# A change to a kernel

A Trainium2 kernel in raw Bass. Each change is traced through the code before it is run; then its result is given, and at the end why.

## The inputs

From the reference program:

~~~python
D_MODEL = 1024
BATCH = 1
SEQ = 1024
DEPTH = 2
N_MIXERS = 3
POOL_WINDOWS = (2, 4, 8, 16)
POOL_GROUPS = len(POOL_WINDOWS)
POOL_GROUP_DIM = D_MODEL // POOL_GROUPS
SGU_CHUNK = 128
SGU_WIDTH = D_MODEL
SGU_HEAD_DIM = 128
SGU_HEADS = SGU_WIDTH // SGU_HEAD_DIM
MLA_HEADS = 16
MLA_Q_LORA = 256
MLA_KV_LORA = 128
MLA_NOPE = 128
MLA_ROPE = 64
MLA_V = 128
ROPE_THETA = 10000.0
Q_BLOCK = 128
D_FF = 4 * D_MODEL
RMS_EPS = 1e-6
LN_EPS = 1e-5
MAX_POS_OFFSET = 4096
N_POOL_LAYERS = len(range(0, DEPTH, N_MIXERS))
N_SGU_LAYERS = len(range(1, DEPTH, N_MIXERS))
N_MLA_LAYERS = len(range(2, DEPTH, N_MIXERS))
DEPTH_2 = 1
GRID_W = 64
HEAD_DIM = 64
D_MIX = D_MODEL
A_HEADS = 8
A_KV_HEADS = 2
B_HEADS = 8
A_WIDTH = A_HEADS * HEAD_DIM
A_KV_WIDTH = A_KV_HEADS * HEAD_DIM
B_WIDTH = B_HEADS * HEAD_DIM
SPLITS = (A_WIDTH, A_KV_WIDTH, A_KV_WIDTH, A_WIDTH, B_WIDTH, B_WIDTH, B_WIDTH, B_WIDTH)
D_IN = sum(SPLITS)
AXIS_DIM = HEAD_DIM // 2
ROPE_PAIRS = AXIS_DIM // 2
def setup_inputs(seed=0):
    out = dict(first_inputs(seed))
    for name, value in second_inputs(seed + 1).items():
        if name != "x":
            out[name + "_2"] = value
    return out
def setup_inputs(seed=0):
    import zlib
    import numpy as np
    out = dict(_drawn_inputs(seed))
    spreads = {}
    factors = {'sgu_ln_g': 4.222,
     'sgu_ln_b': 8.0,
     'sgu_b_s': 2.808,
     'norm_gain_2': 8.0,
     'q_norm_a_2': 8.0,
     'k_norm_a_2': 8.0,
     'na_rpb_2': 35.89,
     'final_norm_gain_2': 7.776}
    for name, (base, spread) in spreads.items():
        noise = np.random.default_rng([zlib.crc32(name.encode()), seed]).standard_normal(out[name].shape)
        drawn = base * np.exp(spread * noise) if base else spread * noise
        out[name] = __import__('jax').numpy.asarray(drawn.astype(out[name].dtype))
    for name, factor in factors.items():
        out[name] = (out[name] * factor).astype(out[name].dtype)
    return out
~~~

## The kernel

This version passes the check below. Parts that the changes do not touch are left out, as marked.

~~~python
import concourse.bass as bass
import numpy as np
from concourse import mybir
F32 = mybir.dt.float32
F32R = mybir.dt.float32r
ALU = mybir.AluOpType
ACT = mybir.ActivationFunctionType
AX_X = mybir.AxisListType.X
P = 128
S = 1024
D = 1024
KT = D // P
NH = 2
H = S // NH
# ... lines 15 to 21 left out
A_BANKS, D_BANKS = 2, 4
# ... lines 23 to 43 left out
    first = [min(max(r - NKH // 2, 0), ROWS - NKH) for r in (2 * qt, 2 * qt + 1)]
# ... lines 45 to 63 left out
    def add(self, **more):
        for name, k in more.items():
            self.n[name] += k
# ... lines 67 to 71 left out
    def loads(self, n, first=0, ahead=0):
# ... lines 73 to 89 left out
def build(nc, x_in, cols_in, const_in, ada_w, pool_w, sgu_in, sgu_ws, sgu_bs, sgu_out, w1, w2,
# ... lines 91 to 110 left out
    both = sb("both", [P, 4])
# ... lines 112 to 125 left out
    TA = sb("TA", [P, 2, H])
    TB = sb("TB", [P, 2, H])
    SQ = sb("SQ", [P, 2, H])
    NB = sb("NB", [P, 4, H], at=t_at)
    SUM = sb("SUM", [P, H])
    acc_at = top[0] = t_at + 16 * S
    acc = sb("acc", [P, D])
    SUM2 = sb("SUM2", [P, H], at=m_at)
    Vhi = sb("Vhi", [P, 2, KT, P], F32R, at=t_at)
    Vlo = sb("Vlo", [P, 2, KT, P], F32R, at=t_at + 4 * 2 * S)
    ws = sb("ws", [P, KT, P], at=acc_at)
    bs = sb("bs", [P, KT, P])
    WShi = sb("WShi", [P, 2, P], F32R)
    WSlo = sb("WSlo", [P, 2, P], F32R)
    V = sb("V", [P, KT, D], at=m_at)
    bstat = sb("bstat", [P, KT, 2, 6], at=t_at)
    mv = sb("mv", [P, KT, 2])
    vstd = sb("vstd", [P, KT])
    vrs = sb("vrs", [P, KT])
    PW = sb("PW", [P, UNIT], at=m_at + 32 * S)
    PO = sb("PO", [P, KT, S], at=h_at + 4 * KT * S)
    XSQ = sb("XSQ", [P, 4, S], at=t_at)
    PAD = 16
    PH = sb("PH", [P, 2, PAD + S], at=m_at + 4 * H)
    PS = sb("PS", [P, 2, PAD + S], at=m_at + 4 * H + 8 * (PAD + S))
    PG = sb("PG", [P, KT, S], at=h_at)
    PF = sb("PF", [P, 16], at=m_at + 4 * H + 24 * (PAD + S) )
    acc2 = sb("acc2", [P, D], at=m_at + 28 * S)
    w_at = m_at + 32 * S
    rows = sb("rows", [1, 2, D], at=w_at + 4 * UNIT)
    row2 = sb("row2", [1, 1, D], at=w_at + 12 * UNIT + 4 * D)
    window = sb("window", [P, 4])
    shift = sb("shift", [P, KT])
    QX = nc.dram_tensor("q_heads", (2, 16, HD, S), F32).ap()
    KX = nc.dram_tensor("k_heads", (2, 12, HD, S), F32).ap()
    VX = nc.dram_tensor("v_heads", (12, S, 2, HD), F32).ap()
    NF, NI = 14 * GRID, 9 * GRID
    BX = nc.dram_tensor("position_bias", (8, P, NF + NI), F32).ap()
    OH = sb("OH", [P, SLOTS, H], F32R, at=m_at)
    OL = sb("OL", [P, SLOTS, H], F32R, at=m_at + 4 * SLOTS * H)
    copies = [sb(f"TA{i}", [P, H], at=x_at + at * S) for i, at in enumerate((20, 22, 24, 30, 12))]
    squared = [sb(f"TB{i}", [P, H], at=t_at + at * S) for i, at in enumerate((4, 6, 10, 12))]
    rope = sb("rope", [P, 2, S], at=acc_at)
    QN = sb("QN", [P, 2, H], at=x_at + 8 * S)
    RT = sb("RT", [P, 2, H], at=x_at + 12 * S)
    COS = sb("COS", [P, 2, H], at=t_at)
    RF = sb("RF", [P, 2, H], at=x_at + 16 * S)
    HR = sb("HR", [P, 2, 8])
    HX = sb("HX", [P, 4, P], at=t_at + 8 * S)
    VF = sb("VF", [P, NH, H], at=x_at + 26 * S)
    qg8 = sb("qg8", [P, 2])
    QS = sb("QS", [P, 2, S], F32R, at=m_at)
    KH = sb("KH", [P, 2, S], F32R, at=m_at + 8 * S)
    KL = sb("KL", [P, 2, S], F32R, at=m_at + 16 * S)
    VT = sb("VT", [P, 2, QT, P], F32R, at=m_at + 24 * S)
    spare = 1 - LAST_SLOT
    bias = (sb("bias0", [P, NF + NI], at=w_at + 4 * UNIT * spare), sb("bias1", [P, NF + NI], at=w_at + 4 * UNIT * (2 + spare)))
    mask = sb("mask", [P, NF + NI], at=acc_at + 9 * S // 2)
    W4hi = sb("W4hi", [P, 2, UNIT], F32R, at=m_at)
    W4lo = sb("W4lo", [P, 2, UNIT], F32R, at=m_at + 8 * UNIT)
    SC = sb("biased", [P, 2, NI], at=t_at + 8 * S)
    PE_ = sb("probs", [P, 2, S], at=t_at)
    neg_max = sb("neg_max", [P, 4])
    top_score = sb("top_score", [P, 2])
    den = sb("den", [P, 4])
    rden = sb("rden", [P, 4])
    PTh = sb("PTh", [P, 2, QT, H], F32R, at=h_at)
    PTl = sb("PTl", [P, 2, QT, H], F32R, at=h_at + 4 * KT * S)
    OT = sb("OT", [P, 2, H], at=acc_at - 7 * S // 2)
    OS = sb("OS", [P, 2, H], at=acc_at + S // 2)
    x_saved = nc.dram_tensor("x_saved", (D, S), F32).ap()
    PS_ALL = nc.alloc_psum_tensor("banks", [P, 8, H], F32)
    A, Dn, B6, B7 = PS_ALL[:, 0:2, :], PS_ALL[:, 2:6, :], PS_ALL[:, 6, :], PS_ALL[:, 7, :]
    SB_, TP, OB = PS_ALL[:, 0:4, :], PS_ALL[:, 4:6, :], PS_ALL[:, 6:8, :]
    def col(name):
        a, b = COLS[name]
        return cols[:, a:b]
    def con(name):
        a, b = CONST[name]
        return const[:, a:b]
# ... lines 206 to 214 stand in the diff
        return stats(hf)[:, 0:8].rearrange("p (t v) -> p v t", v=2)[:, v, :]
    def tile(order, i):
        return (i // KT, i % KT) if order == "down" else (i % 4 // 2, 2 * (i // 4) + i % 2)
    def sums(order, hf):
        return SUM if order == "down" or hf == 0 else SUM2
    def adds(order, i):
        return sum(1 <= tile(order, n)[1] < summed(order) for n in range(i + 1))
    def summed(order):
        return KT - 2 if order == "pooled" else KT - 1
    def pooled_bank(n):
        return PS_ALL[:, (2, 3, 4, 5, 7, 6, 1, 2, 3, 4, 5, 7, 2, 3, 4, 5)[n], :]
    def complete(order, hf):
        return KT * (hf + 1) if order == "down" else 14 + 2 * hf
    def pooled_tile(n):
        return KT - 2 - n // 2 * 2 + n % 2
    def mod_columns(cc):
        return Dn[:, 0, cc * KT:cc * KT + KT] if cc < 2 else A[:, 0, cc * KT:cc * KT + KT]
    def row_bank(cc, h):
        return PS_ALL[0:1, (2, 4, 0)[cc] + h, :]
    def last_weights(c):
        if c < 2:
            slot = LAST_SLOT if c == 0 else 1 - LAST_SLOT
            return Whi[:, slot, :], Wlo[:, slot, :]
        return W4hi[:, c - 2, :], W4lo[:, c - 2, :]
    def head_bank(r):
        return PS_ALL[:, (0, 3, 4, 5)[r] if r < 4 else r % A_BANKS, :]
    def chain_steps(r, middle=False):
        if middle:
            return {5: (2,), 6: (4,)}.get(r, ())
        return {0: (), 1: (), 2: (), 3: (0,), 4: (1,), 5: (3,), 6: (5,)}.get(r, (r - 1,))
    def half_of(r):
        return r % 4 // 2 if r < 8 else r - 8
    sem = nc.alloc_semaphore
    cols_loaded, const_loaded = sem("cols_loaded"), sem("const_loaded")
    x_loaded = [sem(f"x_loaded{k}") for k in range(KT)]
    stage_in = [sem(f"stage_filled{i}") for i in range(STAGES)]
    unit_done = sem("unit_done")
    w_hi = sem("weight_hi")
    a_ready, a_free = sem("a_ready"), sem("a_free")
    d_ready, d_free = sem("d_ready"), sem("d_free")
    tb_ready = sem("tb_ready")
    ta_ready = sem("ta_ready")
    hi_done, lo_done = sem("hi_done"), sem("lo_done")
    sq_done, sum_done, stat_done = sem("square_done"), sem("sum_done"), sem("stat_done")
    g_sq_ready = sem("g_sq_ready")
    std_ready, both_ready, std1_ready = sem("std_ready"), sem("both_ready"), sem("std1_ready")
    x_rescaled = sem("x_rescaled")
    r1_own, r1_ready = sem("r1_own"), sem("r1_ready")
    rstd_own, rstd_ready = sem("rstd_own"), sem("rstd_ready")
    x_sum, x_std, x_rstd = sem("x_sum"), sem("x_std"), sem("x_rstd")
    row_ready, row_copied = sem("row_ready"), sem("row_copied")
    x_paired, x_spread = sem("x_paired"), sem("x_spread")
    own_window, shift_ready = sem("own_window"), sem("shift_ready")
    pooled_g = sem("pooled_scaled")
    pool_w_loaded = sem("pool_w_loaded")
    ada_half, ada_sum, mod_done = sem("ada_half"), sem("ada_sum"), sem("mod_done")
    dve_own, c_ready, set_ready = sem("dve_own"), sem("c_ready"), sem("set_ready")
    gain_ready = sem("gain_ready")
    ws_loaded, ws_masked, bs_ready = sem("ws_loaded"), sem("ws_masked"), sem("bs_ready")
    x_stored, x_back, x_back_first = sem("x_stored"), sem("x_back"), sem("x_back_first")
    x_home = [sem(f"x_home{hf}") for hf in range(NH)]
    bs_own, row_sum = sem("bs_own"), sem("row_sum")
    v_std, v_norm = sem("v_std"), sem("v_norm")
    mixed_own = sem("mixed_own")
    x_scaled = sem("x_scaled")
    slot_stored = [sem(f"slot_stored{i}") for i in range(SLOTS)]
    out_hi, out_lo = sem("slot_hi"), sem("slot_lo")
    rope_loaded, bias_built = sem("rope_loaded"), sem("bias_built")
    head_copied, ss_ready, sd_done = sem("head_copied"), sem("head_sums"), sem("head_std")
    hx_own, hx_done, hs_ready, cos_done = sem("hx_own"), sem("hx_done"), sem("hs_ready"), sem("cos_done")
    qn_done, rot_ready, rf_done = sem("head_normed"), sem("head_rotated"), sem("roped")
    qk_loaded = [sem(f"qk_loaded{i}") for i in range(2)]
    v_loaded = [sem(f"v_loaded{i}") for i in range(2)]
    bias_loaded = [sem(f"bias_loaded{i}") for i in range(2)]
    bias_masked, mask_loaded, bias_added = sem("bias_masked"), sem("mask_loaded"), sem("bias_added")
    s_ready, max_done, exp_done = sem("s_ready"), sem("max_done"), sem("exp_done")
    rd_done, probs_scaled = sem("rd_done"), sem("probs_scaled")
    sums_seen = sem("sums_seen")
    pad_zeroed, window_zeroed = sem("pad_zeroed"), sem("window_zeroed")
    t_ready, th_done, tl_done = sem("t_ready"), sem("th_done"), sem("tl_done")
# ... lines 295 to 322 left out
    def walk(eng, parts):
        do = {**dict.fromkeys(STEPS, nothing), **parts}
        T = Tally()
# ... lines 326 to 351 left out
        def norm(which, order="down"):
            do["norm"](T, which, order)
            count_norm(which == 4, order)
# ... lines 355 to 362 left out
        T.add(q=KT)
        do["pool"](T)
        T.add(u=21, ada=8, mod=4, w=2, c=1, b=16, g=1, d=16)
# ... lines 366 to 407 left out
        T.add(sp=1)
# ... lines 409 to 411 left out
        T.add(a=1)
        split(src_values(1, 0))
        do["values"](T, 0, range(1, 8))
        T.add(a=7)
        split(src_values(1, 1))
        do["values"](T, 1, range(5))
        T.add(a=5)
        split(src_in(sgu_in, 0))
        do["values"](T, 1, range(5, 8))
        T.add(a=3, c=4)
# ... lines 422 to 432 left out
        T.add(h=2 * KT)
# ... lines 434 to 441 left out
        T.add(sp=1)
        norm(4)
        ahead = [src_in(w_in2, c) for c in range(1, 13)] + [src_in(w_out2, c) for c in range(4)]
        for T.lead in range(2):
            do["ahead"](T, ahead[T.lead])
        T.lead = 2
# ... lines 448 to 452 left out
        T.add(c=-1)
        do["v_a"](T)
        T.add(a=2, c=1)
        step("silu", nxt(3), dict(a=4), 0)
        stores("vals", 0, P, P)
        T.add(d=8, o=8, ol=8)
# ... lines 459 to 486 left out
        T.add(x=2 * KT, d=16, h=2 * KT)
# ... lines 488 to 490 left out
    def load_head(eng, T, kind, i, e, what, ahead=0):
# ... lines 492 to 517 left out
    with block:
# ... lines 519 to 790 left out
        def _(act):
# ... lines 792 to 825 left out
            def norm_hi(T, which, n):
                hf, k = n // KT, n % KT
                shift = 0.0 if which == 4 else mod[:, which // 2, (which % 2) * 3 * KT + k:(which % 2) * 3 * KT + k + 1]
# ... lines 829 to 883 left out
            def norm(T, which, order):
                if order != "down":
                    deviation(T, order, 0)
                else:
                    norm_hi(T, which, 2)
                deviation(T, order, 1, which == 4)
                for n in range(3 if order == "down" else 0, 2 * KT):
                    norm_hi(T, which, n)
# ... lines 892 to 997 left out
            def head_std(r):
                if r >= 0:
                    act.wait_ge(ss_ready, r + 1)
                    reach(act, hx_own, r - 1)
                    nc.scalar.activation(HR[:, r % 2, :], Dn[:, 0, 0:8], ACT.Sqrt, scale=1.0 / HD,
# ... lines 1003 to 1007 left out
            def plain(T, what, head):
                for i in range(4):
                    slot = slot_for(T, i)
                    act.wait_ge(d_ready, T("d", i + 1))
                    nc.scalar.activation(OH[:, slot, :], Dn[:, i, :], ACT.Copy,
# ... lines 1013 to 1020 left out
            def vals(T, head, at, n, tokens=range(QT)):
                for i in tokens:
                    slot = slot_for(T, i)
                    act.wait_ge(d_ready, T("d", i + 1))
                    nc.scalar.activation(OH[:, slot, 0:n], Dn[:, i % 4, 0:n], ACT.Copy).then_inc(out_hi, 1)
# ... lines 1026 to 1081 left out
        def _(dve):
# ... lines 1083 to 1122 left out
            def make_gain(T, which):
                if which == 4:
# ... lines 1125 to 1130 left out
                l, sc = which // 2, (which % 2) * 3 * KT + KT
                dve.wait_ge(mod_done, T("mod"))
                nc.vector.scalar_tensor_tensor(out=gain[:, which, :], in0=mod[:, l, sc:sc + KT], scalar=1.0,
                                               in1=col(("mix_g", "mlp_g")[which % 2] + str(l)), op0=ALU.add,
# ... lines 1135 to 1237 left out
            def norm_scaled(T, which, n):
# ... lines 1239 to 1243 left out
                nc.vector.scalar_tensor_tensor(out=NB[:, n % 4, :], in0=X[:, k, half(hf)],
                                               scalar=gain[:, which, k:k + 1], in1=(B7, Dn[:, 0, :])[hf],
                                               op0=ALU.mult, op1=ALU.mult).then_inc(tb_ready, 1)
            def norm_lo(T, which, n):
                hf, k = n // KT, n % KT
                shift = 0.0 if which == 4 else mod[:, which // 2, (which % 2) * 3 * KT + k:(which % 2) * 3 * KT + k + 1]
# ... lines 1250 to 1262 left out
            def norm(T, which, order):
                begun = 3 if order == "down" else 0
                if not begun:
                    make_gain(T, which)
                    invert(T, 0)
                for n in range(begun, 2 * KT + 2):
                    if n == begun + 2:
                        invert(T, 1, which == 4)
                    if n < 2 * KT:
                        norm_scaled(T, which, n)
                    if n >= 2:
                        norm_lo(T, which, n - 2)
# ... lines 1275 to 1278 left out
            def add_to_x(T, gate, then, split_at=()):
                for hf in range(NH):
                    for k in range(KT):
# ... lines 1282 to 1287 left out
                        nc.vector.scalar_tensor_tensor(out=X[:, k, half(hf)], in0=Dn[:, i % D_BANKS, :],
# ... lines 1289 to 1326 left out
            def mix(T, j):
                for h in range(2):
                    head = 2 * j + h
                    for hf in range(NH):
# ... lines 1331 to 1334 left out
                        bank = Dn[:, i % D_BANKS, :]
# ... lines 1336 to 1369 left out
            def last(T):
                for i in range(2 * KT):
# ... lines 1372 to 1381 left out
                    nc.vector.tensor_tensor(X[:, k, half(hf)], Dn[:, i % D_BANKS, :], X[:, k, half(hf)],
# ... lines 1383 to 1391 left out
            def scaled(T, n):
# ... lines 1393 to 1395 left out
                nc.vector.scalar_tensor_tensor(out=X[:, k, half(hf)], in0=X[:, k, half(hf)],
                                               scalar=col("final2")[:, k:k + 1], in1=(B7, Dn[:, 0, :])[hf],
                                               op0=ALU.mult, op1=ALU.mult).then_inc(x_scaled, 1)
            def project(T, j, gate, first, then=None):
# ... lines 1400 to 1403 left out
                for i in range(4):
                    hf, k = i // 2, FT * j + i % 2
                    dve.wait_ge(d_ready, T("d", i + 1))
                    nc.vector.scalar_tensor_tensor(out=X[:, k, half(hf)], in0=Dn[:, i, :], scalar=gate[:, k:k + 1],
# ... lines 1408 to 1457 left out
            def plain(T, what, head):
                for i in range(4):
                    slot = (T.n["o"] + i) % SLOTS
                    dve.wait_ge(out_hi, T("o", i + 1))
                    nc.vector.scalar_tensor_tensor(out=OL[:, slot, :], in0=Dn[:, i, :],
# ... lines 1463 to 1469 left out
            def vals(T, head, at, n):
                for i in range(QT):
                    slot = (T.n["o"] + i) % SLOTS
                    dve.wait_ge(out_hi, T("o", i + 1))
                    nc.vector.tensor_tensor(OL[:, slot, 0:n], Dn[:, i % 4, 0:n], OH[:, slot, 0:n].bitcast(F32),
# ... lines 1475 to 1547 left out
        def _(pe):
# ... lines 1549 to 1581 left out
                stat(T, hf, SQ[:, i % 2, :], False, True)
            def both_stats(T, i):
                hf, k = tile("down", i)
                pe.wait_ge(sq_done, T("q", i + 1))
                pe.wait_ge(g_sq_ready, 2)
                stat(T, hf, SQ[:, i % 2, :], k == 0, k == KT - 1, g_sq[:, k, :])
            def spread(T, hf, bank):
                pe.wait_ge(rstd_own, T("n", hf + 1))
                if T.n["n"] == 0:
                    pe.wait_ge(const_loaded, 16)
                along_columns(bank).then_inc(rstd_ready, 1)
            def along_columns(bank, values=rstd):
                for t in range(4):
                    ins = nc.tensor.matmul(bank[:, t * P:(t + 1) * P], values[:, t:t + 1].broadcast_to([P, P]),
                                           con("ident"), start=True, stop=True)
                return ins
            def completed(T, i, then):
                if i == 2:
                    reach(pe, mod_done, T("mod"))
                    reach(pe, std_ready, T("n"))
                if then == 4 and i >= 2:
                    both_stats(T, i - 2)
                elif i == 9:
                    first_seven(T, "down", 0)
                elif i == 10:
                    eighth(T, "down", 0)
                if i == 12:
                    reach(pe, tb_ready, T("b"))
                    spread(T, 0, B7)
            def ada_rows(u):
                cc, q = u // 4, u % 4
                if u == 0:
                    pe.wait_ge(c_ready, 1)
                if u == 8:
                    pe.wait_ge(x_std, 2)
                pe.wait_ge(stage_in[u % STAGES], 16 * (u // STAGES + 1))
                for k in range(2):
                    for h in range(2):
                        ins = nc.tensor.matmul(row_bank(cc, h), c_act[:, 2 * q + k:2 * q + k + 1],
                                               stage[:, u % STAGES, k * D + h * H:k * D + (h + 1) * H],
                                               start=q + k == 0, stop=q + k == 4)
                        if q == 3 and k == 1 and h == 0:
                            ins.then_inc(row_ready, 1)
                ins.then_inc(unit_done, 1)
            def turn_rows(cc):
                pe.wait_ge(row_copied, 2 * cc + 2)
                row = rows[0:1, cc] if cc < 2 else row2[0:1, 0]
                for j in range(KT):
                    ins = nc.tensor.matmul(mod_columns(cc)[:, j:j + 1], row[:, j * P:(j + 1) * P], ones[0:1, 0:1],
                                           start=True, stop=True)
                return ins
            def opening(T):
                for m in range(4):
                    pe.wait_ge(x_paired, m + 1)
                    for hf in range(NH):
                        for t in range(4):
                            at = hf * H + t * P
                            ins = nc.tensor.matmul(stats(hf)[:, t:t + 1], XSQ[:, 2 * m % 4, at:at + P], ones[:, 0:1],
                                                   start=m == t == 0, stop=m == t == 3)
                        ins.then_inc(x_sum, 1)
                pe.wait_ge(const_loaded, 16)
                for hf, bank in enumerate((B7, B6)):
                    pe.wait_ge(x_rstd, hf + 1)
                    for t in range(4):
                        ins = nc.tensor.matmul(bank[:, t * P:(t + 1) * P], std1[:, hf, t:t + 1].broadcast_to([P, P]),
                                               con("ident"), start=True, stop=True)
                    ins.then_inc(x_spread, 1)
                for u in range(9):
                    ada_rows(u)
                turn_rows(0)
                turn_rows(1).then_inc(ada_sum, 1)
            def norm(T, which, order):
                if which == 4:
                    both_stats(T, 14)
                    both_stats(T, 15)
                elif order == "pooled":
                    pooled_stats(T, 1)
                else:
                    first_seven(T, order, 1)
                    eighth(T, order, 1)
# ... lines 1662 to 1669 stand in the diff
                    hf, d, n = i // 2, i % 2, 4 * j + i
                    reach(pe, d_free, n - 6 if n < 12 else n - 4)
                    if n == 4:
                        pe.wait_ge(tb_ready, 2 * KT)
                    for kk in range(2):
                        pe.wait_ge(pooled_g, 2 * j + kk + 1)
                        w = (2 * g + kk) * 2 * P + d * P
                        ins = nc.tensor.matmul(pooled_bank(n), PW[:, w:w + P], PG[:, 2 * g + kk, half(hf)],
                                               start=kk == 0, stop=kk == 1)
                    ins.then_inc(d_ready, 1)
            def pooled_stats(T, hf):
                pe.wait_ge(sum_done, T("s", adds("pooled", 9 + 2 * hf)))
                stat(T, hf, sums("pooled", hf), True, False)
                for i in (12 + 2 * hf, 13 + 2 * hf):
                    pe.wait_ge(sq_done, T("q", i + 1))
                    stat(T, hf, SQ[:, i % 2, :], False, i % 2 == 1)
            def pool(T):
                for u in (9, 10, 11):
                    ada_rows(u)
                pe.wait_ge(pool_w_loaded, 16)
                pe.wait_ge(mod_done, 1)
                pool_group(T, 0)
                turn_rows(2).then_inc(ada_sum, 1)
                pool_group(T, 1)
                T.add(u=16, mod=2)
                mods(T, 0, 3)
                T.add(u=-16, mod=-2)
                pool_group(T, 2)
                pool_group(T, 3)
                T.add(u=20, mod=3)
                mods(T, 0, 4, acc2)
                T.add(u=-20, mod=-3)
                pooled_stats(T, 0)
            def up(T, par, first=False):
                pe.wait_ge(unit_done, T("uc"))
                for hf in range(NH):
                    if first:
                        for k in range(KT):
# ... lines 1708 to 1713 stand in the diff
                        for k in range(KT):
                            tile_of_up(T, hf, f, k, False)
            def tile_of_up(T, hf, f, k, first):
                ins = product(up_bank(hf * FT + f, first), weights(T, k * UC + f * P),
                              (Hhi[:, k, half(hf)], Hlo[:, k, half(hf)]), k == 0, k == KT - 1)
                if k == KT - 1:
                    ins.then_inc(a_ready, 1)
            def down(T, gate, par, ahead, then=None):
                pe.wait_ge(unit_done, T("uc"))
                for hf in range(NH):
                    for k in range(KT):
                        i = hf * KT + k
                        reach(pe, d_free, T("d", i - D_BANKS + 1))
                        for f in range(FT):
                            if i == 0:
                                pe.wait_ge(lo_done, T("h", -ahead))
                            ins = product(Dn[:, i % D_BANKS, :], weights(T, f * D + k * P),
                                          (Mhi[:, par, f, half(hf)], Mlo[:, par, f, half(hf)]), f == 0, f == FT - 1)
                        ins.then_inc(d_ready, 1)
                        if then is not None:
                            completed(T, i, then)
            def spatial(T):
                pe.wait_ge(ws_masked, KT)
                pe.wait_ge(a_free, T("a", -8))
                for g, bank in enumerate((B6, B7)):
                    ins = nc.tensor.matmul(bank, ones[:], ws[:, 4 * g:4 * g + 4, :], start=True, stop=True)
                ins.then_inc(row_sum, 1)
            def values(T, c, tokens):
                if tokens[0] > 0:
                    return
                a0 = T.n["c"] % 2
                if c == 0:
                    pe.wait_ge(unit_done, T("u", -1))
                    value_part(T, 0, 0, range(4), a0, True)
                    value_part(T, 0, 0, range(4, 8), a0)
                    pe.wait_ge(unit_done, T("u"))
                    value_part(T, 0, 1, range(8), 1 - a0)
                    return
                for part in range(2):
                    tokens = range(4 * part, 4 * part + 4)
                    pe.wait_ge(unit_done, T("u", -1))
                    value_part(T, 1, 0, tokens, a0)
                    pe.wait_ge(unit_done, T("u"))
                    value_part(T, 1, 1, tokens, 1 - a0)
# ... lines 1758 to 1763 stand in the diff
                        if c == 0 and t == 7:
                            pe.wait_ge(tb_ready, T("b"))
                        if c == 1:
                            pe.wait_ge(a_free, T("a", (t if t < 5 else t + 2) - 7))
                    if c == 0:
                        pe.wait_ge(lo_done, T("h", KT * (t // 4) + k + 1 - 2 * KT))
                    bank, tok, w = value_bank(c, t), slice(t * P, (t + 1) * P), slice(k % 4 * H, (k % 4 + 1) * H)
                    nc.tensor.matmul(bank, Hhi[:, k, tok], Whi[:, slot, w], start=k == 0, stop=False)
                    nc.tensor.matmul(bank, Hhi[:, k, tok], Wlo[:, slot, w], start=False, stop=False)
                    ins = nc.tensor.matmul(bank, Hlo[:, k, tok], Whi[:, slot, w], start=False, stop=k == KT - 1)
                    if k == KT - 1:
                        ins.then_inc(a_ready, 1)
            def mix(T, j):
                for h in range(2):
                    pe.wait_ge(lo_done, T("h", 2 * h - 2))
                    for hf in range(NH):
                        i = 2 * h + hf
                        reach(pe, d_free, T("d", i - D_BANKS + 1))
                        for n in range(4):
                            ins = product(Dn[:, i, n * P:(n + 1) * P], (Vhi[:, h, 4 * hf + n, :], Vlo[:, h, 4 * hf + n, :]),
                                          (WShi[:, h, :], WSlo[:, h, :]), True, True)
                        ins.then_inc(d_ready, 1)
            def project(T, j, gate, first, then=None):
                pe.wait_ge(unit_done, T("uc"))
                for i in range(4):
                    hf, f = i // 2, i % 2
                    reach(pe, d_free, T("d", i - D_BANKS + 1))
                    for k in range(KT):
                        if first and f == 0:
                            pe.wait_ge(lo_done, T("h", hf * KT + k + 1 - 2 * KT))
                        ins = product(Dn[:, i, :], weights(T, k * UC + f * P),
                                      (Hhi[:, k, half(hf)], Hlo[:, k, half(hf)]), k == 0, k == KT - 1)
                    ins.then_inc(d_ready, 1)
                    if then is not None and 4 * j + i == 14:
                        reach(pe, std_ready, T("n"))
                        pe.wait_ge(bs_ready, KT)
                        first_seven(T, "project", 0)
                    if then is not None and 4 * j + i == 15:
                        eighth(T, "project", 0)
            def last_part(T, i, first, after):
                hf, k = i // KT, i % KT
                hi, lo = last_weights(k // FT)
                for n in range(first, after):
                    kk = LAST_SPLIT[n]
                    at = kk * UC + k % FT * P
                    if k == 0:
                        pe.wait_ge(lo_done, T("h", hf * KT + n + 1))
                    ins = product(Dn[:, i % D_BANKS, :], (hi[:, at:at + P], lo[:, at:at + P]),
                                  (Hhi[:, kk, half(hf)], Hlo[:, kk, half(hf)]), n == 0, n == KT - 1)
                return ins
            def last(T):
                for i in range(2 * KT):
                    if i % 2 == 0 and i < KT:
                        pe.wait_ge(unit_done, T("u", i // 2 - 3))
                    reach(pe, d_free, T("d", i - D_BANKS + 1))
                    last_part(T, i, 2 if i == 0 else 0, KT).then_inc(d_ready, 1)
                    if i == 0:
                        pe.wait_ge(r1_own, 1)
                        for hf in range(NH):
                            along_columns(A[:, hf, :], std1[:, hf, :]).then_inc(r1_ready, 1)
                    if i == 2:
                        reach(pe, std_ready, T("n"))
                    if i == 9:
                        pe.wait_ge(os_done, T("vg"))
                        first_seven(T, "down", 0)
                    if i == 10:
                        eighth(T, "down", 0)
                    if i == 12:
                        spread(T, 0, B7)
                pe.wait_ge(x_rescaled, 2 * KT)
                first_seven(T, "down", 1)
                eighth(T, "down", 1)
                spread(T, 1, Dn[:, 0, :])
            def heads(T, what, j, nf):
                pe.wait_ge(unit_done, T("uc"))
                if T.n["r"] == 0:
                    return first_heads(T)
                for i in range(2 * nf):
                    hf, f, r = i // nf, i % nf, T.n["r"] + i
                    reach(pe, a_free, T("a", {4: -3, 5: -4}.get(r, i - 1)))
                    for k in range(KT):
                        head_tile(T, r, hf, f, k)
                        if k == 3:
                            head_steps(T, chain_steps(r, middle=True))
                    head_steps(T, chain_steps(r))
            def first_heads(T):
                pe.wait_ge(d_free, T("d"))
                for hf in range(NH):
                    for k in range(KT):
                        pe.wait_ge(lo_done, T("h", hf * KT + k + 1 - 2 * KT))
# ... lines 1854 to 1862 stand in the diff
                              (Hhi[:, k, half(hf)], Hlo[:, k, half(hf)]), k == 0, k == KT - 1)
                if k == KT - 1:
                    ins.then_inc(a_ready, 1)
            def head_steps(T, steps):
                for n in steps:
                    head_sum(T, n)
                    head_spread(n - 1)
                    rotate(n - 2)
            def head_sum(T, r):
                if r >= 0:
                    pe.wait_ge(a_free, r + 1 + T.n["a"] - T.n["r"])
                    if r == 0:
                        pe.wait_ge(tb_ready, T("b"))
                    reach(pe, sd_done, r)
                    for t in range(4):
                        ins = nc.tensor.matmul(Dn[:, 0, 2 * t:2 * t + 2], squared[r % len(squared)][:, t * P:(t + 1) * P],
                                               con("pairs")[:, 0:P:HD], start=True, stop=True)
                    ins.then_inc(ss_ready, 1)
            def head_spread(r):
                if r >= 0:
                    pe.wait_ge(hx_done, r + 1)
                    reach(pe, qn_done, r)
                    for t in range(4):
                        ins = nc.tensor.matmul(B6[:, t * P:(t + 1) * P], HX[:, t, :], con("ident"),
                                               start=True, stop=True)
                    ins.then_inc(hs_ready, 1)
            def rotate(r):
                if r >= 0:
                    pe.wait_ge(qn_done, r + 1)
                    reach(pe, rf_done, r)
                    nc.tensor.matmul(B7, con("rot"), QN[:, r % 2, :], start=True, stop=True).then_inc(rot_ready, 1)
            def plain(T, what, head):
                project(T, 0, None, False)
            def v_a(T):
                for hf in range(NH):
                    reach(pe, a_free, T("a", hf - A_BANKS + 1))
                    for k in range(KT):
                        ins = product(A[:, hf, :], weights(T, k * UC + P),
                                      (Hhi[:, k, half(hf)], Hlo[:, k, half(hf)]), k == 0, k == KT - 1)
                    ins.then_inc(a_ready, 1)
                    if hf == 0:
                        head_sum(T, 9)
                    head_spread(8 + hf)
                    rotate(7 + hf)
            def silu(T, j):
                if j > 0:
                    return up(T, 0)
                pe.wait_ge(unit_done, T("uc"))
                for i in range(4):
                    hf, f = i // FT, i % FT
                    reach(pe, a_free, T("a", i - A_BANKS + 1))
                    for k in range(KT):
                        tile_of_up(T, hf, f, k, False)
                    if i == 0:
                        rotate(9)
                        pe.wait_ge(sd_done, 10)
                    if i < 2:
                        turn_values(T, i)
            def turn_values(T, hf):
                pe.wait_ge(a_free, T("a", hf - 1))
                for t in range(4):
                    reach(pe, d_free, T("d", 4 * hf + t - D_BANKS + 1))
                    nc.tensor.transpose(Dn[:, t, 0:P], VF[:, hf, t * P:(t + 1) * P], con("ident")).then_inc(d_ready, 1)
            def vals(T, head, at, n):
                pe.wait_ge(unit_done, T("uc"))
                c = T.n["c"] % 2
                for i in range(QT):
                    reach(pe, d_free, T("d", i - D_BANKS + 1))
                    tok, bank = slice(i * P, (i + 1) * P), Dn[:, i % D_BANKS, 0:n]
                    for k in range(KT):
                        w = slice(k * UC + at, k * UC + at + n)
                        nc.tensor.matmul(bank, Hhi[:, k, tok], Whi[:, c, w], start=k == 0, stop=False)
                        nc.tensor.matmul(bank, Hhi[:, k, tok], Wlo[:, c, w], start=False, stop=False)
                        ins = nc.tensor.matmul(bank, Hlo[:, k, tok], Whi[:, c, w], start=False, stop=k == KT - 1)
                    ins.then_inc(d_ready, 1)
            def scores(T, u, kind, n, before):
                e, qt = u // QT, u % QT
                k0 = 0 if kind == "A" else neighbourhood(qt)[0] * GRID
                if qt == 0:
                    pe.wait_ge(qk_loaded[e], T.loads(6 * 16))
# ... lines 1943 to 2032 left out
    both = np.concatenate([full.reshape(P, -1), inner.reshape(P, -1)], axis=1)
# ... lines 2034 to 2067 left out
~~~

## The check

Each version is built for the chip and then run in the instruction-level simulator with its race detector on. The run must end, and the outputs must be finite and agree with the reference within bounds. A version can fail by a data race, a semaphore race, a deadlock, NaN or inf, wrong values, a read of memory that it has not written, or a refusal by the build. The simulator fills memory that was never written with NaN and refuses most reads of bytes that still belong to an earlier tile.

## Change 1, to the kernel above

~~~diff
--- before.py
+++ after.py
@@ -206,9 +206,9 @@
     def half(hf):
         return slice(hf * H, (hf + 1) * H)
     def value_bank(c, t):
-        return PS_ALL[:, ((0, 1, 3, 4, 5, 6, 7, 2), (0, 1, 3, 4, 5, 2, 0, 1))[c][t], :]
+        return PS_ALL[:, ((0, 5, 3, 4, 1, 6, 7, 2), (0, 5, 3, 4, 1, 2, 0, 5))[c][t], :]
     def up_bank(i, first):
-        return PS_ALL[:, (0, 1, 3, 4)[i] if first else i % A_BANKS, :]
+        return PS_ALL[:, (0, 5, 3, 4)[i] if first else i % A_BANKS, :]
     def stats(hf):
         return (B6, A[:, 1, :])[hf]
     def pair_of(hf, v):
@@ -1662,8 +1662,10 @@
                 if order != "down":
                     pe.wait_ge(tb_ready, T("b"))
                     spread(T, 0, B7)
-                if which != 4:
-                    spread(T, 1, Dn[:, 0, :])
+            def second_spread(T):
+                T.add(n=-2)
+                spread(T, 1, Dn[:, 0, :])
+                T.add(n=2)
             def pool_group(T, j):
                 g = 3 - j
                 for i in range(4):
@@ -1708,6 +1710,8 @@
                             pe.wait_ge(lo_done, T("h", hf * KT + k + 1 - 2 * KT))
                             for f in range(FT):
                                 tile_of_up(T, hf, f, k, True)
+                            if hf == 0 and k == 2:
+                                second_spread(T)
                         continue
                     for f in range(FT):
                         reach(pe, a_free, T("a", hf * FT + f - A_BANKS + 1))
@@ -1758,6 +1762,8 @@
             def value_part(T, c, kh, tokens, slot, k_first=False):
                 ks = range(4 * kh, 4 * kh + 4)
                 for t, k in [(t, k) for k in ks for t in tokens] if k_first else [(t, k) for t in tokens for k in ks]:
+                    if k_first and (t, k) == (0, 3):
+                        second_spread(T)
                     if k == 0:
                         if c == 0 and t == 6:
                             pe.wait_ge(tb_ready, T("b", -KT))
@@ -1854,9 +1860,7 @@
                         for f in range(FT):
                             head_tile(T, hf * FT + f, hf, f, k)
                         if hf == 0 and k == 2:
-                            T.add(n=-2)
-                            spread(T, 1, Dn[:, 0, :])
-                            T.add(n=2)
+                            second_spread(T)
                 head_steps(T, chain_steps(3))
             def head_tile(T, r, hf, f, k):
                 ins = product(head_bank(r), weights(T, k * UC + f * P),
~~~

### Trace

**1. The diff, hunk by hunk.**
- `value_bank`: c=0 becomes banks 0,5,3,4,1,6,7,2. c=1 becomes 0,5,3,4,1,2,0,5. Banks 1 and 5 swap.
- `up_bank` with `first`: 0,1,3,4 becomes 0,5,3,4.
- PE `norm`: `spread(T, 1, Dn[:, 0, :])` into bank 2 is removed for `which != 4`. `second_spread` is new; it shifts `n` by -2 and back.
- `up` with `first`: `second_spread` after hf=0, k=2.
- `value_part` with `k_first`: `second_spread` before (t,k) = (0,3).
- `first_heads`: the same lines, now a call.

**2. Is the spread emitted once per norm?** `up(first=True)` meets `hf == 0 and k == 2` once. In `value_part` only one call passes True, with c=0, kh=0, tokens 0..3. Its list is (0,0),(1,0),(2,0),(3,0),(0,1)...(0,3), so the pair (0,3) occurs once. Tokens 4..7 run without the flag. `values` returns at once for `tokens[0] > 0`, so those later calls add nothing. One per norm, given a `first` up after norms 1 and 3 and values after norm 2; those walk lines are left out.

**3. Semaphore numbers.** `spread` waits `rstd_own` at `T("n", hf + 1)`. Inside `norm` the tally held n=N, so the wait was N+2. Afterwards the tally stands at N+2 if `count_norm` adds 2, and -2 restores N. `count_norm` is left out; `first_heads` used the same -2 after norm 4. At N=0, `if T.n["n"] == 0: pe.wait_ge(const_loaded, 16)` is merely repeated. The `rstd_ready` increments keep their order: hf 0 in `norm`, then hf 1.

**4. Can the later spread starve its own inputs?** PE must see three `lo_done` increments before issuing it.
- Pooled order: DVE starts at n=0. At n=2 it runs `invert(T, 1, ...)`, then `norm_lo(0)`. At n=4 it reaches `norm_lo(2)`. Scaled tiles 0..4 use `B7`, since hf = n // KT = 0.
- Other orders than "down" also start at 0.
- "Down" order: the loop starts at 3. `norm_lo(1)` runs at n=3, `norm_lo(2)` at n=4, and `invert(T, 1)` at n=5. PE then waits for `rstd_own` N+2, which n=5 supplies.

The first consumer of bank 2 is `norm_scaled(8)`. ACT computes `deviation(T, order, 1, ...)` before `norm_hi` 3 in the "down" order and before `norm_hi` 0 otherwise, from statistics PE issued inside `norm`. Nothing for k=0..2 needs bank 2, so no cycle appears here.

**5. Is there another PE wait before the spread that needs the whole norm?** `up` begins `pe.wait_ge(unit_done, T("uc"))`; `values` waits `unit_done` at `T("u", -1)`. If that weight unit were split by DVE only after its `norm`, DVE would stop at tile 8 for bank 2 while PE waited for the unit: a deadlock. The tallies bear on this. After the pool, `T.add(u=21, ada=8, mod=4, w=2, c=1, ...)` moves the unit count beyond the 20 ada units, so one weight unit is already accounted for before norm 1. In `values` c=0, the first part takes the unit before the newest, and `pe.wait_ge(unit_done, T("u"))` for the newest comes after the spread. The split order in the walk is left out for norms 2 and 3, so this remains a risk, not a finding.

**6. What protected bank 1?** `stats(1)` is `A[:, 1, :]`, bank 1. The old spread's `rstd_own` wait implied those sums had been read before a product overwrote them. With the wait moved, writing bank 1 at k=0 in the "down" order could destroy unread sums. The mapping now gives t=1 and up tile 1 bank 5 instead. Bank 1 is first written by value token 4, in the second `value_part`, after the spread has waited for N+2. After an up, bank 1 returns with ordinary `i % A_BANKS`, later still. The old protection is replaced.

**7. Is bank 5 free at k=0?** Bank 5 is `Dn[:, 3, :]`.
- Before norm 2: `down` tile 15 uses index 3. DVE adds it into X, and its square is what `eighth(T, "down", 1)` covers; the body is left out. The companion `both_stats` and `pooled_stats` show the wait, `sq_done` at i+1.
- Before norm 1: `pooled_bank(15)` is 5, and `pooled_stats(T, 1)` waits `sq_done` for entries 14 and 15.
- Before norm 3: project tile 15 is index 3, ahead of `eighth`.

A square of X follows the DVE read of that bank, so the completed read precedes the new matmul. The Trainium skill's page "PSUM — Partial Sum Buffer" requires engines to be kept apart by bank and quadrant, and this chain does that.

**8. The c=1 drains.** Let `a` be base+8. The wait is `(t if t < 5 else t + 2) - 7`.
- t=0: base+1, bank 0, held by c0 t0.
- t=1: base+2, bank 5, c0 t1.
- t=4: base+5, bank 1, c0 t4.
- t=5: base+8, bank 2, c0 t7.
- t=6: base+9, bank 0, c1 t0.
- t=7: base+10, bank 5, c1 t1.

Every reused bank has the matching release.

**9. Who takes the swapped banks next?** A following ordinary up waits base+15 for bank 0 and base+16 for bank 1; bank 1 was c1 t4, released at base+13. `mix` writes bank 5 at i=3, where c1 t7 now lies. It first waits `lo_done` for the V halves; layer-normed V needs every channel of every token, including c1 t7. For the MLP, `down` waits `lo_done` at `T("h", -ahead)` before its first product, so M from up tile 1 has been read before i=3 writes bank 5.

**10. Bank 2 and accumulation bits.** Interleaving the spread with open groups in banks 0,5,3,4 touches only bank 2. By that same PSUM page, `first_mm` clears only its own bank and written quadrants, so no sum loses its bits. Token 7 takes bank 2 after `tb_ready` at `T("b")`; `down` takes it after M exists. Both follow the DVE reads. `rstd` is not rewritten early: `norm_scaled(8)` depends on the second spread, and the next inversion comes after it in DVE order.

**11. Weighing.** No printed line yields a fault. The riskiest new access is the bank 5 product at k=0, closed by the square wait preceding the norm's final statistics. The remaining doubts are unseen split order and whether the unseen drains address banks through `up_bank` and `value_bank`. The forecast is a pass.

Verdict before the run: it passes the check (chance of passing: 82 in 100).

### Result

The version passed the check. It also gave the right result on a Trainium2 chip.

## Why change 1 passed

A near version failed with a data race:

~~~text
PsumBankConflict: PSUM bank conflict (core 0): Activation READ(banks) and the earlier PE WRITE(banks) both use PSUM bank 1, partitions 0-31, and nothing orders them: the earlier instruction is PE instruction #3358 and engine Activation is only synchronized with PE instructions through #3340.
Prior Instruction I-10173 :  PE Matmult out=[dt.float32@banks_set+512:[[4096, 128], [1, 512]]] in=[dt.float32r@Whi_68_set+2560:[[4096, 128], [1, 512]], dt.float32r@Hlo_65_set+1152:[[8192, 128], [1, 128]]] start_tensor_calc=False stop_tensor_calc=False tile_size=(128, 128) tile_position=(0, 0) 
[cut]
~~~

From that version to this one:

~~~diff
--- before.py
+++ after.py
@@ -207,7 +207,7 @@
         return slice(hf * H, (hf + 1) * H)
     def value_bank(c, t):
-        return PS_ALL[:, ((0, 1, 3, 4, 5, 6, 7, 2), (0, 1, 3, 4, 5, 2, 0, 1))[c][t], :]
+        return PS_ALL[:, ((0, 5, 3, 4, 1, 6, 7, 2), (0, 5, 3, 4, 1, 2, 0, 5))[c][t], :]
     def up_bank(i, first):
-        return PS_ALL[:, (0, 1, 3, 4)[i] if first else i % A_BANKS, :]
+        return PS_ALL[:, (0, 5, 3, 4)[i] if first else i % A_BANKS, :]
     def stats(hf):
         return (B6, A[:, 1, :])[hf]
~~~

The change moves the hf=1 spread from the end of PE's `norm` to after k=0, 1 and 2 of the first products. That spread's `rstd_own` wait had stood between the last statistics in `stats(1)`, which is `A[:, 1, :]`, bank 1, and the first product into bank 1. Without it there, in the "down" order before `values` the first three k steps run while Activation may still be reading those sums.

The new tables keep these products out of bank 1. `value_bank` gives token 1 bank 5 and `up_bank` gives `(0, 5, 3, 4)[i]`. Bank 1 now goes to value token 4, in the second `value_part`, after `second_spread` has waited for `rstd_own`.

The near version kept bank 1 in both tables. Its PE write has output offset 512, so bank 1. `Hlo` offset 1152 is 1024 + 128: k=1, token 1, which comes before (0, 3). Activation was synchronized only through PE #3340, while the write is #3358. The message does not name the Activation instruction; likely it is the statistics read for hf=1.

The deciding rule comes from the message and the skill's PSUM page: two engines in one bank and quadrant must be ordered. In the passing kernel before the change, the spread inside `norm` supplied that order.

The trace in hindsight. The forecast was right. Step 6 decided it: it named bank 1, the removed `rstd_own` protection and the swapped tables, which are the near version's fault and its cure.

One detail of step 3 is false: it places the hf 0 spread in `norm` for every norm, but in the "down" order `completed` issues it at `i == 12`. The order of the `rstd_ready` increments, hf 0 and then hf 1, still holds. 

Recounted: bank 5 as `Dn[:, 3, :]`, `pooled_bank(15)` = 5, the c=1 waits from base+1 to base+10, and the later up's base+15 and base+16.

Steps 2, 3, 5, 7 and 9 leaned on left-out lines: the walk, `count_norm`, the split order, the body of `eighth` and the normalization of V. The simulator pass settles for that run the deadlock doubt of step 5 and the unseen drain addresses of step 11; the chip run separately gave the right result.

To carry over. When a matmul that carries a semaphore wait is moved later past other matmuls, list the PSUM banks those now write ahead of it, and check that no other engine may still be reading one of them under the order that wait used to give.
